# A change to a kernel

A Trainium2 kernel in raw Bass. Each change is traced through the code before it is run; then its result is given, and at the end why.

## The inputs

From the reference program:

~~~python
D_MODEL = 1024
BATCH = 1
SEQ = 256
DEPTH = 2
CTX_LEN = 256
GRID_W = 64
N_MIXERS = 2
N_HEADS = 8
HEAD_DIM = 64
V_DIM = 2 * HEAD_DIM
QK_WIDTH = N_HEADS * 2 * HEAD_DIM
V_WIDTH = N_HEADS * V_DIM
ROPE_THETA = 10000.0
ROPE_PAIRS = HEAD_DIM // 4
N_FOURIER_GROUPS = 4
FOURIER_GROUP = D_MODEL // N_FOURIER_GROUPS
D_FF = 2816
N_MOD = 9
Q_BLOCK = 128
EPS = 1e-6
N_ATTN_LAYERS = (DEPTH + N_MIXERS - 1) // N_MIXERS
N_FOURIER_LAYERS = DEPTH // N_MIXERS
DEPTH_2 = 1
CHUNK = 64
SB_BLOCK = 128
SB_HEADS = 8
SB_HEAD_DIM = 64
SB_WIDTH = SB_HEADS * SB_HEAD_DIM
RET_HEADS = 8
RET_QK_DIM = 64
RET_V_DIM = 128
RET_QK_WIDTH = RET_HEADS * RET_QK_DIM
RET_V_WIDTH = RET_HEADS * RET_V_DIM
IN_COLS = 3 * SB_WIDTH + 2 * RET_QK_WIDTH + 2 * RET_V_WIDTH
N_BRANCHES = 2
ROPE_BASE = 10000.0
N_GROUPS = 4
EXPERTS_PER_GROUP = 4
N_EXPERTS = N_GROUPS * EXPERTS_PER_GROUP
TOP_K_IN_GROUP = 2
D_FF_EXPERT = 512
_drawn_inputs = setup_inputs
def setup_inputs(seed=0):
    out = dict(first_inputs(seed))
    for name, value in second_inputs(seed + 1).items():
        if name != "x":
            out[name + "_2"] = value
    return out
def setup_inputs(seed=0):
    import zlib
    import numpy as np
    out = dict(_drawn_inputs(seed))
    spreads = {}
    factors = {'attn_q_g': 3.68,
     'attn_k_g': 4.026,
     'attn_lam_q1': 3.816,
     'attn_lam_k1': 5.071,
     'attn_lam_q2': 3.929,
     'attn_lam_k2': 8.0,
     'norm_mix_g_2': 2.679,
     'b_gate_2': 6.304,
     'ret_norm_g_2': 5.062,
     'norm_ffn_g_2': 3.184,
     'b_group_router_2': 4.149,
     'b_expert_router_2': 4.061,
     'norm_final_g_2': 2.841}
    for name, (base, spread) in spreads.items():
        noise = np.random.default_rng([zlib.crc32(name.encode()), seed]).standard_normal(out[name].shape)
        drawn = base * np.exp(spread * noise) if base else spread * noise
        out[name] = __import__('jax').numpy.asarray(drawn.astype(out[name].dtype))
    for name, factor in factors.items():
        out[name] = (out[name] * factor).astype(out[name].dtype)
    return out
~~~

## The kernel

This version passes the check below. Parts that the changes do not touch are left out, as marked.

~~~python
from contextlib import ExitStack
import numpy as np
import concourse.bass as bass
from concourse import mybir
F32 = mybir.dt.float32
F32R = mybir.dt.float32r
ALU = mybir.AluOpType
ACT = mybir.ActivationFunctionType
AX_X = mybir.AxisListType.X
P = 128
D = 1024
KD = D // P
SEQ = 256
CTX = 256
BOTH = SEQ + CTX
X_COLS = slice(CTX, BOTH)
# ... lines 17 to 26 left out
MOD_FIRST = 3 * D // MOD_W
# ... lines 28 to 52 left out
IN_GROUP = 4
ONE_BLOCK = 2
EXP_FF = 512
BIG = 1e30
SLOTS = 5 * P
SLOTS_FIRST = 2 * P
RAWS = 8
# ... lines 60 to 64 left out
PAIRS = N_EXPERTS // 2
# ... lines 66 to 69 left out
XG_SLOTS = 4 * P
# ... lines 71 to 131 left out
        at, n = CONST[name]
# ... lines 133 to 148 left out
    before = (i[:, None] < i[None, :]).astype(np.float32)
    put("keep", np.concatenate([before, np.ones((P, P)), before], 1))
    put("first", np.tile(np.array([4.0, 3.0, 2.0, 1.0]), (P, 1)))
# ... lines 152 to 233 left out
def build(nc, t, out):
# ... lines 235 to 239 left out
    with ExitStack() as ctx:
# ... lines 241 to 257 left out
        xs = sb("xs", KD * BOTH)
# ... lines 259 to 289 left out
        rstd = sb("rstd", BOTH)
# ... lines 291 to 320 left out
        A = At(region)
# ... lines 322 to 344 left out
        A = At(region)
        A.at = modw_at
# ... lines 347 to 352 left out
        A = At(region)
# ... lines 354 to 369 left out
        A = At(region)
        uhi = A("uhi", 2 * D, F32R)
        ulo = A("ulo", 2 * D, F32R)
        xghi = A("xghi", KD * XG_SLOTS, F32R)
        xglo = A("xglo", KD * XG_SLOTS, F32R)
# ... lines 375 to 386 left out
        sg_small = sb("sg_small", SEQ, at=rv_at + 4 * (2 * SLOTS))
# ... lines 388 to 394 left out
        def bank(b, n=512, first=0, parts=slice(0, P)):
            return ps[parts, 512 * b + first:512 * b + first + n]
# ... lines 397 to 406 left out
        slot_landed = [sem(f"slot_landed{m}") for m in range(MOD_FIRST)]
# ... lines 408 to 437 left out
        moe_hi = sem("moe_hi")
        moe_lo = sem("moe_lo")
        moe_used = sem("moe_used")
        def x_half(x):
            return x[:, :].rearrange("p (k n) -> p k n", k=KD)[:, :, X_COLS]
        def two(b):
# ... lines 444 to 449 left out
        def tn(name, n=0):
            if name not in TINY:
                TINY[name] = (sum(w for _, w in TINY.values()), n)
            at, n = TINY[name]
            assert n and at + n <= 192, name
            return tiny[:, at:at + n]
        def tn2(name, n=0):
            return tn(name, 2 * n).rearrange("p (h n) -> p h n", h=2)
# ... lines 458 to 460 left out
        def ring(hi_, i):
            j = i % RING
            if j < U:
                return (hi if hi_ else lo)[:, j * SLOT:(j + 1) * SLOT]
            at = (j - U + (0 if hi_ else 2)) * SLOT
            return ring_lo[:, at:at + SLOT]
        def raw_slab(i):
            j = i % RAWS
            return (raw if j < U else raw_more)[:, j % U * SLOT:(j % U + 1) * SLOT]
# ... lines 470 to 479 left out
        def blocks_in(t, b):
            if t == ONE_BLOCK and b == 0:
                return (0,)
            return (((0, 1), (SMALL,)), ((2,), (3,)))[t // IN_GROUP][b]
        def blocks_before(t):
            return 3 * min(t, IN_GROUP) + 2 * max(t - IN_GROUP, 0) - (1 if t > ONE_BLOCK else 0)
        def lows_before(t):
            return 2 * t - (1 if t > ONE_BLOCK else 0)
        def silu_order(t):
            return blocks_in(t, 0) + blocks_in(t, 1)
        def turned_with(t, b):
            return blocks_in(t, b)[::-1]
        def turn_order(t):
            return turned_with(t, 0) + turned_with(t, 1)
# ... lines 494 to 499 stand in the diff
        Y_ORDER = (0, 1, 3, 2)
        def side(b):
            return b % 2
        def gate_of(b):
            return bank(3, SEQ) if b == SMALL else bank(GATE_BANK[b])
        def up_of(b):
            return bank(3, SEQ, SEQ) if b == SMALL else bank(UP_BANK[b])
# ... lines 507 to 523 left out
        def const(name, cols_=None):
            at, n = CONST[name]
            return cst[:, at:at + (n if cols_ is None else cols_)]
        def col(name, k=0):
            at = VEC[name] + k
            return cols[:, at:at + 1]
# ... lines 530 to 545 left out
        def chunk(x, c, width=None, part=slice(0, BOTH)):
            width = width or (NORM_W if x is nhi else BOTH)
            w = (part.stop if part.stop is not None else width) - (part.start or 0)
            return x[:, bass.ds(c * width + (part.start or 0), w)]
# ... lines 550 to 626 left out
        S = {}
# ... lines 628 to 665 left out
        def _(sp):
# ... lines 667 to 727 left out
            def late_units(js):
                for j in js:
# ... lines 730 to 733 left out
                    l, m, dst, landed_, _ = row_unit(MOD_FIRST + j)
                    mod_unit(l, m, dst[:, :], landed_)
            def ffn(name, w_gu, w_d, mods=False, ahead=None):
                at = 0
                for th, size in enumerate(THIRDS):
                    if ahead:
                        ahead(th)
                    r0, rounds, _ = ph[f"{name}.up{th}"]
# ... lines 742 to 757 left out
                    r0, rounds, _ = ph[f"{name}.down{th}"]
# ... lines 759 to 768 left out
            def plain(name, w, c0, nk=KD, after=None):
                r0, rounds, _ = ph[name]
# ... lines 771 to 787 left out
            for i, name in enumerate(("attn_lam_q1", "attn_lam_k1", "attn_lam_q2", "attn_lam_k2")):
                sp.dma_start(lamv[:, 64 * i:64 * i + 64], t[name][0:1, :].to_broadcast([P, 64])).then_inc(S["in_lam"], 16)
# ... lines 790 to 792 left out
            def waves(th):
                if th == 1:
                    sp.wait_ge(evacuated, 4 * ph["l0f2.up0"][0])
                    sp.dma_start(dft[:, :], t["dft"]).then_inc(S["in_dft"], 16)
# ... lines 797 to 800 left out
            for dst, src in ((hhi, edge_hi), (hlo, edge_lo)):
                sp.dma_start(edge_rows(dst).bitcast(F32), src[:, :].bitcast(F32)).then_inc(S["in_dft"], 16)
# ... lines 803 to 821 left out
            sp.dma_start(rbias[:, 0:4], t["b_group_router_2"][0:1, :].to_broadcast([P, 4])).then_inc(S["in_router"], 16)
            sp.dma_start(rbias[:, 4:20], t["b_expert_router_2"][0:1, :].to_broadcast([P, 16])).then_inc(S["in_router"], 16)
# ... lines 824 to 830 left out
            sp.dma_start(gfin[:, :], t["norm_final_g_2"].rearrange("(a n) -> a n", a=1).to_broadcast([P, D])).then_inc(S["in_router"], 16)
            sp.wait_ge(slab_done, U * (ph["wout"][0] + 2))
            experts = {}
            def expert_at(t_, b, ready):
                p = IN_GROUP * rank_of(t_, b) + t_ % IN_GROUP
                sp.wait_ge(S["rt_order"], ready)
                experts[t_, b] = sp.value_load(order[0:1, p:p + 1], min_val=0, max_val=N_GROUPS * IN_GROUP - 1)
            def expert_rows(w, t_, b):
# ... lines 839 to 850 stand in the diff
            for t_ in range(PAIRS):
                for half in range(2):
                    for b in range(2):
                        if half == 0:
# ... lines 855 to 868 left out
        def _(act):
            link_at = [0]
            def link(ins):
                link_at[0] += 1
                ins.then_inc(act_link, 1)
                act.wait_ge(act_link, link_at[0])
            def split_hi(r, u, nk, wait_done=True):
# ... lines 876 to 878 left out
                nc.scalar.activation(hi[:, u * SLOT:u * SLOT + nk * P], raw[:, u * SLOT:u * SLOT + nk * P], ACT.Copy).then_inc(hi_ready, 1)
# ... lines 880 to 1100 left out
            def exps(n):
# ... lines 1102 to 1104 left out
                for c in range(2):
                    ti = 2 * (n % 2) + c
                    nc.scalar.activation(ee[:, ti * BOTH:(ti + 1) * BOTH], bank(4 + ti), ACT.Exp, bias=mx[:, ti:ti + 1],
                                         scale=q_scale(n)[:, c:c + 1], accum_out=rsum[:, ti:ti + 1]).then_inc(S["exp_done"], 1)
# ... lines 1109 to 1189 left out
            def beside(T):
                for c in range(4):
                    if T == SBO_AT[c]:
                        act.wait_ge(S["sbo_done"], c + 1)
                        nc.scalar.activation(chunk(nhi, c, part=X_COLS), bank(6, SEQ), ACT.Copy).then_inc(S["sb_hi"], 1)
                for c in range(4):
                    if T == Z_AT[c]:
# ... lines 1197 to 1201 left out
                        nc.scalar.activation(wk(0), wk(1), ACT.Ln, bias=const("ones", 1)).then_inc(S["sp_done"], 1)
# ... lines 1203 to 1215 left out
                if T == ROOT_AT + 1:
                    act.wait_ge(S["ro_var"], 2)
                    nc.scalar.activation(rstd[:, 0:SEQ], rv_[:, 0:SEQ], ACT.Sqrt).then_inc(S["ro_rstd"], 1)
# ... lines 1219 to 1227 left out
            def ret_hi(h):
                act.wait_ge(S["mix_full"], h + 1)
                nc.scalar.activation(chunk(nhi, h, part=X_COLS), yr[:, h * SEQ:(h + 1) * SEQ], ACT.Copy).then_inc(S["ro_hi"], 1)
# ... lines 1231 to 1234 left out
            def mix_hi(c):
                act.wait_ge(S["gate_raw"], c + 1)
                nc.scalar.activation(chunk(nhi, c, part=slice(0, SEQ)), gates[:, c * SEQ:(c + 1) * SEQ], ACT.Copy).then_inc(S["mix_hi"], 1)
# ... lines 1238 to 1240 left out
            for q in range(4):
                act.wait_ge(S["xt_turned"], q + 1)
                for h in range(2):
                    nc.scalar.activation((hf, sg)[q // 2][:, (2 * q % 4 + h) * SEQ:(2 * q % 4 + h + 1) * SEQ].rearrange("p (k f) -> p k f", k=2), turned_pair(q)[:, :, h], ACT.Square,
                                         accum_out=tn("ss", 8)[:, 2 * q + h:2 * q + h + 1]).then_inc(S["xt_sq"], 1)
                nc.scalar.activation(token_pair(uhi, q), turned_pair(q), ACT.Copy).then_inc(S["xt_hi"], 1)
            act.wait_ge(var_ready, 15)
            nc.scalar.activation(tn("rstd", 2), tn("inv", 2), ACT.Sqrt).then_inc(rstd_ready, 1)
            for h in range(2):
                act.wait_ge(S["rt_max"], h + 1)
                nc.scalar.activation(tn("e", 8)[:, 4 * h:4 * h + 4], lg[:, 20 * h:20 * h + 4], ACT.Exp, bias=tn("negm", 2)[:, h:h + 1],
                                     accum_out=tn("sum", 2)[:, h:h + 1]).then_inc(S["rt_exp"], 1)
            def gather_hi(k, first):
                act.wait_ge(S["g_ps"], (0 if first else KD) + k + 1)
# ... lines 1255 to 1261 stand in the diff
                    if t_:
                        act.wait_ge(S["m_hidden"], blocks_before(t_))
                    else:
                        act.wait_ge(S["ws_ready"], 1)
                    nc.scalar.activation(sg_of(b), gate_of(b), ACT.Silu, scale=wslot[:, 5 * b + 4:5 * b + 5]).then_inc(S["m_silu"], 1)
            def hidden_hi(t_, blocks):
# ... lines 1268 to 1273 stand in the diff
                q = split_no[i]
                act.wait_ge(slot_landed[i % RAWS], 16 * (i // RAWS + 3))
                if q >= RING:
                    act.wait_ge(moe_used, SPLIT[q - RING] + 1)
                nc.scalar.activation(ring(True, q), raw_slab(i), ACT.Copy).then_inc(moe_hi, 1)
            def y_hi(t_, b):
                act.wait_ge(moe_used, down_index(t_, DOWN_SLABS - 1, 0 if b in blocks_in(t_, 0) else 1) + 1)
                for n in range(2):
                    at = side(b) * D + n * 512
                    nc.scalar.activation(uhi[:, at:at + 512], bank(Y_BANK[b] + n), ACT.Copy).then_inc(S["yo_hi"], 1)
# ... lines 1284 to 1290 stand in the diff
            nc.scalar.activation(tn("e2", 2), tn("d", 2), ACT.Exp).then_inc(S["rt_e2"], 1)
            def moe_step(t_, m):
                if t_ == 0 and m == 10:
                    for k in range(KD):
# ... lines 1295 to 1318 left out
            for n in range(2):
                act.wait_ge(moe_used, down_index(PAIRS - 1, DOWN_SLABS - 1, 0) + n)
                nc.scalar.activation(uhi[:, n * 512:(n + 1) * 512], bank(Y_BANK[2] + n), ACT.Copy).then_inc(S["yo_hi"], 1)
            for n in range(2):
                for h in range(2):
                    act.wait_ge(S["x_added"], 2 + 2 * n + h + 1)
                    nc.scalar.activation((hf, sg)[n][:, h * 512:(h + 1) * 512], x_tok[:, h * D + n * 512:h * D + (n + 1) * 512], ACT.Square, scale=ROOT_MEAN,
                                         accum_out=tn("ss", 8)[:, 2 * n + h:2 * n + h + 1]).then_inc(S["xt_sq"], 1)
            act.wait_ge(var_ready, 16)
            nc.scalar.activation(tn("rstd", 2), tn("inv", 2), ACT.Sqrt).then_inc(rstd_ready, 1)
            act.wait_ge(rstd_ready, 9)
            act.wait_ge(S["x_added"], 8)
            nc.scalar.activation(out_t[:, D:2 * D], out_t[:, D:2 * D], ACT.Copy, scale=tn("rstd", 2)[:, 1:2]).then_inc(rstd_ready, 1)
# ... lines 1332 to 1334 left out
        def _(dve):
            link_at = [0]
            def link(ins):
                link_at[0] += 1
                ins.then_inc(dve_link, 1)
                dve.wait_ge(dve_link, link_at[0])
            v = nc.vector
            def split_lo(r, u, nk):
                dve.wait_ge(hi_ready, U * r + u + 1)
                s = slice(u * SLOT, u * SLOT + nk * P)
                v.tensor_tensor(lo[:, s], raw[:, s], hi[:, s].bitcast(F32), ALU.subtract).then_inc(lo_ready, 1)
# ... lines 1346 to 1390 left out
            def late_split(name):
                r0, rounds, _ = ph[name]
# ... lines 1393 to 1457 left out
            def finish_lo(s, k):
                gain, _ = fin_columns(s, k)
# ... lines 1460 to 1624 left out
                v.tensor_scalar(sqsum[:, i * P:(i + 1) * P], const("ident"), rstd[:, i:i + 1], None, ALU.mult).then_inc(x_made, 1)
# ... lines 1626 to 1796 left out
                v.tensor_tensor(root_rows(h).rearrange("p (q n) -> p q n", q=2), const("ident").unsqueeze(1).to_broadcast([P, 2, P]),
                                tr[:, 3 * UNITS + 2 * h:3 * UNITS + 2 * h + 2].unsqueeze(2).to_broadcast([P, 2, P]), ALU.mult).then_inc(S["on_diag"], 1)
# ... lines 1799 to 1954 left out
            def ret_scale(h):
                y = yr[:, h * SEQ:(h + 1) * SEQ]
                dve.wait_ge(S["ro_spread"], h + 1)
                v.scalar_tensor_tensor(out=y, in0=y, scalar=col("ret_norm", h), in1=bank(4 + h % 4, SEQ), op0=ALU.mult, op1=ALU.mult).then_inc(S["ro_scaled"], 1)
# ... lines 1959 to 1963 left out
            def ret_lo(h):
                dve.wait_ge(S["ro_hi"], h + 1)
                v.tensor_tensor(chunk(nlo, h, part=X_COLS), yr[:, h * SEQ:(h + 1) * SEQ], chunk(nhi, h, part=X_COLS).bitcast(F32), ALU.subtract).then_inc(S["ro_lo"], 1)
# ... lines 1967 to 1986 left out
            def mix_lo(c):
                dve.wait_ge(S["mix_hi"], c + 1)
                v.tensor_tensor(chunk(nlo, c, part=slice(0, SEQ)), gates[:, c * SEQ:(c + 1) * SEQ], chunk(nhi, c, part=slice(0, SEQ)).bitcast(F32),
                                ALU.subtract).then_inc(S["mix_lo"], 1)
# ... lines 1991 to 2002 left out
            def pair_lo(q):
                dve.wait_ge(S["xt_hi"], q + 1)
                v.tensor_copy(token_pair(x_tok, q), turned_pair(q))
                v.tensor_tensor(token_pair(ulo, q), turned_pair(q), token_pair(uhi, q).bitcast(F32), ALU.subtract).then_inc(S["xt_lo"], 1)
            def pair_rows(c):
                if c in (3, 5, 7):
                    pair_lo((c - 3) // 2)
            plain("wout", add_to_x(SEQ, lambda c: [1.0]), side=pair_rows)
            def inverse(sums, n):
                dve.wait_ge(S["xt_sq"], n)
                link(v.reduce_sum(tn("mean", 2), sums, AX_X))
# ... lines 2014 to 2027 stand in the diff
            chosen4 = chosen.rearrange("p h (g j) -> p h g j", g=4)
            rows = lg[:, :].rearrange("p (r j) -> p r j", j=4)
            ahead = hf_small[:, 0:120].rearrange("p (r j d) -> p r j d", j=4, d=3)
# ... lines 2031 to 2035 left out
            better = scratch(40)
            better4 = better.rearrange("p (h r j) -> p h r j", h=2, j=4)
# ... lines 2038 to 2042 left out
                ins = v.scalar_tensor_tensor(out=l3[:, h], in0=bank(6 + h, 20), scalar=tn("rstd", 2)[:, h:h + 1], in1=rbias[:, :], op0=ALU.mult, op1=ALU.add)
            link(ins)
            for d in range(1, 4):
                v.tensor_tensor(ahead[:, :, 0:4 - d, d - 1], rows[:, :, d:4], rows[:, :, 0:4 - d], ALU.is_gt)
                ins = v.tensor_tensor(ahead[:, :, 4 - d:4, d - 1], rows[:, :, 0:d], rows[:, :, 4 - d:4], ALU.is_ge)
            link(ins)
            link(v.reduce_sum(better.rearrange("p (r j) -> p r j", j=4), ahead, AX_X))
            link(v.tensor_scalar(group, better4[:, :, 0], 0.5, None, ALU.is_lt))
            for h in range(2):
                ins = v.scalar_tensor_tensor(out=chosen4[:, h], in0=better4[:, h, 1:5], scalar=1.5, in1=group[:, h].unsqueeze(2).to_broadcast([P, 4, 4]),
                                             op0=ALU.is_lt, op1=ALU.mult)
# ... lines 2054 to 2060 stand in the diff
            load_key, least, base, users = scratch(16), tn("least", 4), tn("base", 4), tn("users", 4)
            key_above = scratch(16).rearrange("p (g n) -> p g n", g=4)
            fewest, largest = scratch(16), scratch(16)
            fewest4 = fewest.rearrange("p (g j) -> p g j", g=4)
            counts, loads = bank(1, 4), bank(1, 16, 4).rearrange("p (g j) -> p g j", g=4)
            load_users = scratch(16).rearrange("p (g j) -> p g j", g=4)
            def by_two(x):
                return x.unsqueeze(1).to_broadcast([P, 2] + list(x.shape)[1:])
            v.scalar_tensor_tensor(out=key, in0=counts, scalar=8.0, in1=const("first"), op0=ALU.mult, op1=ALU.add)
# ... lines 2070 to 2080 left out
            v.tensor_copy(order[:, 0:4], tn("now", 4)).then_inc(S["rt_order"], 1)
# ... lines 2082 to 2102 left out
            def place_tokens(a, b):
                for h in range(2):
                    v.tensor_scalar(pmat[:, h * SLOTS + a:h * SLOTS + b], slot_row("iota")[:, a:b], tn("slot", 2)[:, h:h + 1], None,
                                    ALU.is_equal).then_inc(S["rt_place"], 1)
# ... lines 2107 to 2110 left out
            ranked, of_rank = sg_small[:, 160:172].rearrange("p (r g) -> p r g", r=3), sg_small[:, 172:220].rearrange("p (r g j) -> p r g j", r=3, g=4)
            link(v.tensor_tensor(ranked, above.unsqueeze(1).to_broadcast([P, 3, 4]), slot_row("four")[:, 1:4].unsqueeze(2).to_broadcast([P, 3, 4]), ALU.is_equal))
            link(v.tensor_tensor(of_rank, ranked.unsqueeze(3).to_broadcast([P, 3, 4, 4]), fewest4.unsqueeze(1).to_broadcast([P, 3, 4, 4]), ALU.mult))
            for r in range(3):
                ins = v.tensor_tensor(wide_rank(r), of_rank[:, r].rearrange("p g j -> p (g j)").unsqueeze(1).to_broadcast([P, 4, 16]), experts, ALU.mult)
            link(ins)
            link(v.reduce_sum(sg_small[:, 220:232], wide_ranks, AX_X))
            v.tensor_copy(order[:, 4:16], sg_small[:, 220:232]).then_inc(S["rt_order"], 1)
            def gather_lo(k, first):
# ... lines 2120 to 2170 stand in the diff
                link(v.tensor_copy(w, bank(3, 25).rearrange("p (b n) -> p b n", n=5)))
                v.tensor_tensor(w[:, :, 0:4], w[:, :, 0:4], w[:, :, 4:5].to_broadcast([P, 5, 4]), ALU.mult).then_inc(S["ws_ready"], 1)
            def hidden(t_, blocks, used):
                dve.wait_ge(moe_used, used)
                for b in blocks:
# ... lines 2176 to 2178 left out
                    j = 5 * b + t_ % IN_GROUP
                    v.scalar_tensor_tensor(out=hf_of(b), in0=up_of(b), scalar=wslot[:, j:j + 1], in1=sg_of(b), op0=ALU.mult, op1=ALU.mult).then_inc(S["m_hidden"], 1)
            def hidden_lo(t_, blocks):
                for b in blocks:
# ... lines 2183 to 2185 left out
                    v.tensor_tensor(mh_of(1, t_, b), turned_of(b), mh_of(0, t_, b).bitcast(F32), ALU.subtract).then_inc(S["mh_lo_done"], 1)
            def y_lo(b):
                for n in range(2):
                    at = side(b) * D + n * 512
                    dve.wait_ge(S["yo_hi"], y_sent(b, n))
                    v.tensor_tensor(ulo[:, at:at + 512], bank(Y_BANK[b] + n), uhi[:, at:at + 512].bitcast(F32), ALU.subtract).then_inc(S["yo_lo"], 1)
            def small_add(t_):
                dve.wait_ge(moe_used, down_index(t_, DOWN_SLABS - 1, 1) + 1)
# ... lines 2194 to 2248 left out
            v.scalar_tensor_tensor(out=out_t[:, 0:D], in0=x_tok[:, 0:D], scalar=tn("rstd", 2)[:, 0:1], in1=gfin[:, :],
                                   op0=ALU.mult, op1=ALU.mult).then_inc(S["fin_out"], 1)
        @block.tensor
        def _(pe):
# ... lines 2253 to 2264 left out
            def slab(r, u, nk, T, xh, xl, part, first=False):
                n_lo, part_lo = rest_of(T, part)
                ready(r, u, first)
                for k in range(nk):
                    h_, l_ = chunk(xh, k, part=part), chunk(xl, k, part=part_lo)
# ... lines 2270 to 2273 left out
            def first_pair(r, nk, T, xh, xl, part, chunk_ready, first=False):
# ... lines 2275 to 2277 left out
                for k in range(nk):
                    chunk_ready(k)
                    h_, l_ = chunk(xh, k, part=part), chunk(xl, k, part=part_lo)
# ... lines 2281 to 2286 left out
            def rows_pairs(name, T, side=None):
                r0, rounds, _ = ph[name]
                def two_slabs(x, p, k):
                    return x[:, 2 * p * SLOT:2 * (p + 1) * SLOT].rearrange("p (u n) -> p u n", u=2)[:, :, k * P:(k + 1) * P]
                for i in range(rounds):
                    for p in range(2):
                        ready(r0 + i, 2 * p + 1)
                        for b in range(T // P):
                            part = slice(b * P, (b + 1) * P)
                            o = bank(2 * p + b // 2, 2 * P, 2 * P * (b % 2)).rearrange("p (u n) -> p u n", u=2)
                            for k in range(KD):
                                h_, l_ = chunk(nhi, k, part=part), chunk(nlo, k, part=part)
# ... lines 2299 to 2332 left out
            def unit_rows(m):
# ... lines 2334 to 2336 left out
                _, _, w, landed_, at = row_unit(m)
# ... lines 2338 to 2358 left out
            def turn(batch):
# ... lines 2360 to 2364 left out
                for b in range(2):
                    if not rows:
                        l, m, _, _, _ = row_unit(batch_units(batch)[0])
# ... lines 2368 to 2387 left out
            def ffn(name, T, norm, mods=False, squares=None):
                n_up, part_up = (N_COLS_LATE, X_SHIFT) if T == SEQ else (T, tok(T))
                xh, xl = (nhi, nlo) if T == SEQ else (wide_hi, wide_lo)
# ... lines 2391 to 2462 left out
            def chunks(u, ks):
                for k in ks:
                    h_, l_ = chunk(wide_hi, k, part=tok(BOTH)), chunk(wide_lo, k, part=tok(BOTH))
# ... lines 2466 to 2590 left out
            def value_half(i):
# ... lines 2592 to 2601 left out
                for k in range(4 * part, 4 * part + 4):
                    h_, l_ = (chunk(x, k, part=slice(b * P, (b + 1) * P)) for x in (wide_hi, wide_lo))
# ... lines 2604 to 2672 left out
            def wo_pair(u0, k):
# ... lines 2674 to 2678 left out
                h_, l_ = chunk(nhi, k, part=slice(0, SEQ)), chunk(nlo, k, part=slice(0, SEQ))
# ... lines 2680 to 2769 left out
            def beside(T):
# ... lines 2771 to 2801 left out
                if T in ROT_AT:
# ... lines 2803 to 2807 left out
                    for i, x in enumerate((rq, rk)):
                        pe.matmul(bank(4 + i, SEQ), const("rot32"), x[:, j * SEQ:(j + 1) * SEQ], start=True, stop=True).then_inc(S["rot_ps"], 1)
# ... lines 2810 to 2835 left out
                for b in range(HEAD_BATCHES):
                    if T == SPREAD_AT[b]:
# ... lines 2838 to 2841 left out
                        for h in range(b * TILES, (b + 1) * TILES):
                            pe.matmul(bank(4 + h % TILES, SEQ), tile_rows(h), rstd[tile_of(h), 0:SEQ], start=True, stop=True).then_inc(S["ro_spread"], 1)
# ... lines 2844 to 2857 left out
            plain("retout", part=X_COLS, chunk_ready=lambda k: pe.wait_ge(S["ro_lo"], k + 1))
            def chunk_rows(k):
# ... lines 2860 to 2863 left out
                if k % 2 == 0 and q >= 2:
                    pe.wait_ge(S["xt_lo"], q - 1)
                x = chunk(xs, k, part=X_COLS)
                for h in range(2):
                    ins = pe.transpose(turned_pair(q)[:, k % 2, h], x[:, h * P:(h + 1) * P], const("ident"))
                if k % 2:
                    ins.then_inc(S["xt_turned"], 1)
                for h in range(2):
                    ins = pe.matmul(bank(6 + h, 20), x[:, h * P:(h + 1) * P], wr[:, 20 * k:20 * k + 20], start=(k == 0), stop=(k == KD - 1))
                    if k == KD - 1:
                        ins.then_inc(S["rt_ps"], 1)
# ... lines 2875 to 2880 stand in the diff
            pe.matmul(bank(1, 20), ones, sel[:, 0:20], start=True, stop=False)
# ... lines 2882 to 2890 stand in the diff
                    pe.wait_ge(S["g_lo"], k - 3)
                for j, u in enumerate((uhi, ulo)):
                    for h in range(2):
                        ins = pe.matmul(o, u[:, h * D + k * P:h * D + (k + 1) * P], pmat[:, h * SLOTS + n0:h * SLOTS + n0 + n],
                                        start=(j == h == 0), stop=(j == h == 1))
                ins.then_inc(S["g_ps"], 1)
            def turn_places():
                pe.wait_ge(S["rt_place"], 4)
                pe.wait_ge(S["g_lo"], KD - 1)
                for b in range(5):
                    for h in range(2):
                        ins = pe.transpose(ps[:, 4 * 512 + b * SEQ + h * P:4 * 512 + b * SEQ + (h + 1) * P], pmat[:, h * SLOTS + b * P:h * SLOTS + (b + 1) * P].bitcast(F32), const("ident"))
# ... lines 2903 to 2909 stand in the diff
                return raw_slab(i)
# ... lines 2911 to 2928 stand in the diff
                w = slab_whole(i)
                if c == 4:
                    pe.wait_ge(S["m_silu"], blocks_before(t_) + silu_order(t_).index(SMALL) + 1)
                o = gate_of(SMALL) if c < 4 else up_of(SMALL)
# ... lines 2933 to 2937 left out
                ins.then_inc(moe_used, 1)
            def down_slab(t_, c, b_):
                i = down_index(t_, c, b_)
                h_, l_ = slab_split(i)
                e = t_ % IN_GROUP
                for b in blocks_in(t_, b_):
                    xh, xl = (mh_of(n, t_, b)[:, c * P:(c + 1) * P] for n in range(2))
# ... lines 2945 to 2949 left out
                ins.then_inc(moe_used, 1)
            def down_small(t_, c):
# ... lines 2952 to 2957 left out
                ins.then_inc(moe_used, 1)
# ... lines 2959 to 2973 left out
            def scatter_large(h):
                if h == 0:
                    pe.wait_ge(S["yo_lo"], 4)
                    pe.wait_ge(S["ys_added"], IN_GROUP)
# ... lines 2978 to 2983 left out
            def slot_weight_sums():
                pe.wait_ge(S["rt_weights"], 1)
                for b in range(5):
                    for h in range(2):
                        ins = pe.matmul(bank(3, 5, 5 * b), pmat[:, h * SLOTS + b * P:h * SLOTS + (b + 1) * P].bitcast(F32), tn2("w5", 5)[:, h],
# ... lines 2989 to 2999 stand in the diff
                    gather(2 * c + 5, True)
                if c == 2:
                    turn_places()
            slot_weight_sums()
# ... lines 3004 to 3007 left out
            for c in range(4):
                pe.wait_ge(S["g_lo"], KD + 2 * c + 2)
# ... lines 3010 to 3015 left out
            for t_ in range(1, PAIRS):
                for half in range(2):
                    for b in range(2):
                        if half == 0:
                            pe.wait_ge(S["mh_hi_done"], blocks_before(t_) if b else blocks_before(t_ - 1) + (1 if t_ - 1 == ONE_BLOCK else 2))
# ... lines 3021 to 3029 left out
                pe.wait_ge(S["m_silu"], blocks_before(t_) + (1 if t_ == ONE_BLOCK else 2))
# ... lines 3031 to 3044 left out
            for n in range(2):
                for c in range(DOWN_SLABS):
                    h_, l_ = slab_split(down_index(PAIRS - 1, c, 0))
                    xh, xl = (mh_of(j, PAIRS - 1, 2)[:, c * P:(c + 1) * P] for j in range(2))
# ... lines 3049 to 3052 left out
                ins.then_inc(moe_used, DOWN_SLABS - 1 if n == 0 else 1)
# ... lines 3054 to 3082 left out
~~~

## The check

Each version is built for the chip and then run in the instruction-level simulator with its race detector on. The run must end, and the outputs must be finite and agree with the reference within bounds. A version can fail by a data race, a semaphore race, a deadlock, NaN or inf, wrong values, a read of memory that it has not written, or a refusal by the build. The simulator fills memory that was never written with NaN and refuses most reads of bytes that still belong to an earlier tile.

## Change 1, to the kernel above

~~~diff
--- before.py
+++ after.py
@@ -494,6 +494,10 @@
         WHOLE = [up_index(t, c, 1) for t in range(IN_GROUP) for c in range(UP_SLABS)] + [down_index(t, c, 1) for t in range(IN_GROUP) for c in range(DOWN_SLABS)]
         SPLIT = [i for i in range(N_EXPERTS * (UP_SLABS + DOWN_SLABS)) if i not in WHOLE]
         split_no = {i: q for q, i in enumerate(SPLIT)}
+        def parts_before(i):
+            return split_no[i] + (1 if i else 0)
+        def first_bank(k):
+            return (6, 7, 2, 3)[k % 4]
         GATE_BANK = {0: 0, 1: 1, 2: 0, 3: 1, SMALL: 3}
         UP_BANK = {0: 2, 1: 0, 2: 2, 3: 3, SMALL: 3}
         Y_BANK = {0: 4, 1: 6, 2: 4, 3: 6, SMALL: 1}
@@ -839,12 +843,16 @@
                 return w[0].rearrange("e (k p) n -> p e k n", p=P)[:, bass.ds(experts[t_, b], 1)]
             def moe_slab(i, src):
                 if i - RAWS in split_no:
-                    sp.wait_ge(moe_lo, split_no[i - RAWS] + 1)
+                    sp.wait_ge(moe_lo, parts_before(i - RAWS) + 1)
                 elif i >= RAWS:
                     sp.wait_ge(moe_used, i - RAWS + 1)
                 sp.dma_start(raw_slab(i), src).then_inc(slot_landed[i % RAWS], 16)
             def up_load(t_, c, b):
                 w = expert_rows(t["w_exp_gate_2"] if c < 4 else t["w_exp_up_2"], t_, b)
+                if t_ == c == b == 0:
+                    for j, half_landed in enumerate((slot_landed[0], S["in_dft"])):
+                        sp.dma_start(raw_slab(0)[:, j * 512:(j + 1) * 512], w[:, :, j:j + 1].rearrange("p a k n -> p (a k n)")).then_inc(half_landed, 16)
+                    return
                 moe_slab(up_index(t_, c, b), w[:, :, 2 * (c % 4):2 * (c % 4) + 2].rearrange("p a k n -> p (a k) n"))
             def down_load(t_, c, b):
                 moe_slab(down_index(t_, c, b), expert_rows(t["w_exp_down_2"], t_, b)[:, :, c].rearrange("p a n -> p (a n)"))
@@ -1255,7 +1263,7 @@
                 at = k * XG_SLOTS + (0 if first else SLOTS_FIRST)
                 if not first:
                     nc.scalar.activation(xg_small[:, k * HALF:(k + 1) * HALF], bank(4 + k % 4, HALF, SEQ), ACT.Copy, scale=col("norm_ffn", k))
-                nc.scalar.activation(xghi[:, at:at + SEQ], bank(4 + k % 4, SEQ), ACT.Copy, scale=col("norm_ffn", k)).then_inc(S["g_hi"], 1)
+                nc.scalar.activation(xghi[:, at:at + SEQ], bank(first_bank(k) if first else 4 + k % 4, SEQ), ACT.Copy, scale=col("norm_ffn", k)).then_inc(S["g_hi"], 1)
             def silu(t_, blocks, used):
                 act.wait_ge(moe_used, used)
                 for b in blocks:
@@ -1268,6 +1276,13 @@
                 for b in blocks:
                     act.wait_ge(S["m_turned"], blocks_before(t_) + turn_order(t_).index(b) + 1)
                     nc.scalar.activation(mh_of(0, t_, b), turned_of(b), ACT.Copy).then_inc(S["mh_hi_done"], 1)
+            def first_slab_hi():
+                for j in range(2):
+                    act.wait_ge(slot_landed[0], 48)
+                    if j:
+                        act.wait_ge(S["in_dft"], 64)
+                    at = slice(j * 512, (j + 1) * 512)
+                    nc.scalar.activation(ring(True, 0)[:, at], raw_slab(0)[:, at], ACT.Copy).then_inc(moe_hi, 1)
             def moe_split_hi(i):
                 if i not in split_no:
                     return
@@ -1284,7 +1299,7 @@
             for i in range(4):
                 gather_hi(2 * i, True)
                 gather_hi(2 * i + 1, True)
-                moe_split_hi(i)
+                first_slab_hi() if i == 0 else moe_split_hi(i)
             act.wait_ge(S["sm_ps"], 1)
             nc.scalar.activation(smat[:, :], ps[:, 4 * 512:4 * 512 + 5 * SEQ], ACT.Copy).then_inc(S["sm_done"], 1)
             act.wait_ge(S["rt_e2"], 1)
@@ -2014,14 +2029,6 @@
                 link(v.tensor_scalar(tn("mean", 2), tn("mean", 2), 1.0 / D, EPS, ALU.mult, ALU.add))
                 v.reciprocal(tn("inv", 2), tn("mean", 2)).then_inc(var_ready, 1)
             inverse(tn("ss", 8).rearrange("p (q h) -> p h q", h=2), 8)
-            def best(x, out, top):
-                first = const("first").unsqueeze(1).to_broadcast([P, 2, 4])
-                eq, at = tn2("eq", 4), tn2("at", 1)
-                link(v.reduce_max(tn(top, 2), x, AX_X))
-                link(v.tensor_tensor(eq, x, tn2(top, 1).to_broadcast([P, 2, 4]), ALU.is_ge))
-                link(v.tensor_tensor(eq, eq, first, ALU.mult))
-                link(v.reduce_max(tn("at", 2), eq, AX_X))
-                return v.tensor_tensor(out, eq, at.to_broadcast([P, 2, 4]), ALU.is_ge)
             l3 = lg[:, :].rearrange("p (h n) -> p h n", h=2)
             sel = tn("sel", 40).rearrange("p (h n) -> p h n", h=2)
             group, chosen = sel[:, :, 0:4], sel[:, :, 4:20]
@@ -2054,7 +2061,6 @@
             ins.then_inc(S["rt_onehot"], 1)
             link(v.reduce_max(tn("gmax", 2), l3[:, :, 0:4], AX_X))
             v.tensor_scalar(tn("negm", 2), tn("gmax", 2), -1.0, None, ALU.mult).then_inc(S["rt_max"], 2)
-            pair_lo(3)
             dve.wait_ge(S["in_router"], 96)
             dve.wait_ge(S["rt_counts"], 1)
             key, kmax, above, place = tn("key", 4), tn("kmax", 1), tn("above", 4), tn("place", 4)
@@ -2120,51 +2126,68 @@
                 dve.wait_ge(S["g_hi"], (0 if first else KD) + k + 1)
                 at = k * XG_SLOTS + (0 if first else SLOTS_FIRST)
                 at = slice(at, at + SEQ)
-                v.scalar_tensor_tensor(out=xglo[:, at], in0=bank(4 + k % 4, SEQ), scalar=col("norm_ffn", k), in1=xghi[:, at].bitcast(F32),
+                v.scalar_tensor_tensor(out=xglo[:, at], in0=bank(first_bank(k) if first else 4 + k % 4, SEQ), scalar=col("norm_ffn", k), in1=xghi[:, at].bitcast(F32),
                                        op0=ALU.mult, op1=ALU.subtract).then_inc(S["g_lo"], 1)
             def moe_split_lo(i):
                 if i not in split_no:
                     return
                 q = split_no[i]
-                dve.wait_ge(moe_hi, q + 1)
+                dve.wait_ge(moe_hi, parts_before(i) + 1)
                 v.tensor_tensor(ring(False, q), raw_slab(i), ring(True, q).bitcast(F32), ALU.subtract).then_inc(moe_lo, 1)
             for i in range(4):
-                gather_lo(2 * i, True)
-                gather_lo(2 * i + 1, True)
-                moe_split_lo(i)
+                for j in range(2):
+                    gather_lo(2 * i + j, True)
+                    if i == 0:
+                        dve.wait_ge(moe_hi, j + 1)
+                        at = slice(j * 512, (j + 1) * 512)
+                        v.tensor_tensor(ring(False, 0)[:, at], raw_slab(0)[:, at], ring(True, 0)[:, at].bitcast(F32), ALU.subtract).then_inc(moe_lo, 1)
+                if i:
+                    moe_split_lo(i)
                 if i == 1:
+                    pair_lo(3)
+                if i == 2:
                     place_tokens(SLOTS_FIRST, SLOTS)
-            spread = sg_small[:, 64:96].rearrange("p (h j g) -> p h j g", h=2, j=4)
-            link(v.tensor_tensor(spread, l3[:, :, 4:20].rearrange("p h (g j) -> p h j g", g=4), group.unsqueeze(2).to_broadcast([P, 2, 4, 4]), ALU.mult))
-            link(v.reduce_sum(tn2("in", 4), spread, AX_X))
-            link(best(tn2("in", 4), tn2("one", 4), "v1"))
-            link(v.scalar_tensor_tensor(out=tn2("in", 4), in0=tn2("one", 4), scalar=-BIG, in1=tn2("in", 4), op0=ALU.mult, op1=ALU.add))
-            link(best(tn2("in", 4), tn2("two", 4), "v2"))
-            v.tensor_tensor(tn("d", 2), tn("v2", 2), tn("v1", 2), ALU.subtract).then_inc(S["rt_e2"], 1)
+            def by_group(x):
+                return x.rearrange("p h (g j) -> p h j g", g=4)
+            spread, placed = (sg_small[:, at:at + 32].rearrange("p (h j g) -> p h j g", h=2, j=4) for at in (64, 96))
             turned_by = sg_small[:, 0:32].rearrange("p (h j g) -> p h j g", h=2, j=4)
+            chosen_rank, shifted = tn2("chosen_rank", 4), tn2("shifted", 4)
+            one_two = sg_small[:, 160:192].rearrange("p (m h n) -> p m h n", m=2, h=2)
+            first_choice, second_choice = one_two[:, 0], one_two[:, 1]
+            in_group = group.unsqueeze(2).to_broadcast([P, 2, 4, 4])
+            v.tensor_tensor(spread, by_group(l3[:, :, 4:20]), in_group, ALU.mult)
+            v.tensor_tensor(placed, by_group(better.rearrange("p (h n) -> p h n", h=2)[:, :, 4:20]), in_group, ALU.mult)
             for h in range(2):
                 ins = v.tensor_tensor(turned_by[:, h], group[:, h].unsqueeze(1).to_broadcast([P, 4, 4]), fewest.rearrange("p (g j) -> p j g", g=4), ALU.mult)
             link(ins)
-            v.reduce_sum(tn2("shifted", 4), turned_by, AX_X)
+            v.reduce_sum(tn2("in", 4), spread, AX_X)
+            v.reduce_sum(shifted, turned_by, AX_X)
+            link(v.reduce_sum(chosen_rank, placed, AX_X))
+            v.reduce_max(tn("v1", 2), tn2("in", 4), AX_X)
+            for n in range(2):
+                v.tensor_scalar(first_choice[:, :, 4 * n:4 * n + 4], chosen_rank, 0.5, None, ALU.is_lt)
+                ins = v.tensor_scalar(second_choice[:, :, 4 * n:4 * n + 4], chosen_rank, 1.0, None, ALU.is_equal)
+            link(ins)
+            link(v.tensor_tensor(tn2("in", 4), tn2("in", 4), second_choice[:, :, 0:4], ALU.mult))
+            link(v.reduce_sum(tn("v2", 2), tn2("in", 4), AX_X))
+            v.tensor_tensor(tn("d", 2), tn("v2", 2), tn("v1", 2), ALU.subtract).then_inc(S["rt_e2"], 1)
+            turns = sg_small[:, 192:256].rearrange("p (m h j t) -> p m h j t", m=2, h=2, j=4)
+            for j in range(IN_GROUP):
+                at = (j - ONE_BLOCK) % IN_GROUP
+                for m in range(2):
+                    ins = v.tensor_tensor(turns[:, m, :, j], one_two[:, m, :, at:at + 4], shifted[:, :, j:j + 1].to_broadcast([P, 2, 4]), ALU.mult)
+            link(ins)
+            in_turn = sg_small[:, 128:144].rearrange("p (m h t) -> p m h t", m=2, h=2)
+            link(v.reduce_sum(in_turn.rearrange("p m h t -> p (m h) t"), turns.rearrange("p m h j t -> p (m h) t j"), AX_X))
             w5 = tn2("w5", 5)
             dve.wait_ge(S["rt_exp"], 2)
             dve.wait_ge(S["rt_e2"], 2)
+            v.tensor_tensor(in_turn[:, 1], in_turn[:, 1], tn2("e2", 1).to_broadcast([P, 2, 4]), ALU.mult)
             link(v.scalar_tensor_tensor(out=tn("den", 2), in0=tn("e2", 2), scalar=1.0, in1=tn("sum", 2), op0=ALU.add, op1=ALU.mult))
+            v.tensor_tensor(in_turn[:, 0], in_turn[:, 0], in_turn[:, 1], ALU.add)
+            v.tensor_copy(w5[:, :, 4:5], tn2("rstd", 1))
             link(v.reciprocal(tn("g1", 2), tn("den", 2)))
-            link(v.tensor_tensor(tn("g2", 2), tn("g1", 2), tn("e2", 2), ALU.mult))
-            link(v.tensor_tensor(tn2("one", 4), tn2("one", 4), tn2("g1", 1).to_broadcast([P, 2, 4]), ALU.mult))
-            link(v.tensor_tensor(tn2("two", 4), tn2("two", 4), tn2("g2", 1).to_broadcast([P, 2, 4]), ALU.mult))
-            v.tensor_copy(w5[:, :, 4:5], tn2("rstd", 1))
-            twice = tn2("twice", 8)
-            for n in range(2):
-                ins = v.tensor_tensor(twice[:, :, 4 * n:4 * n + 4], tn2("one", 4), tn2("two", 4), ALU.add)
-            link(ins)
-            turns = sg_small[:, 32:64].rearrange("p (h j t) -> p h j t", h=2, j=4)
-            for j in range(IN_GROUP):
-                at = (j - ONE_BLOCK) % IN_GROUP
-                ins = v.tensor_tensor(turns[:, :, j], twice[:, :, at:at + 4], tn2("shifted", 4)[:, :, j:j + 1].to_broadcast([P, 2, 4]), ALU.mult)
-            link(ins)
-            v.reduce_sum(w5[:, :, 0:4], turns.rearrange("p h j t -> p h t j"), AX_X).then_inc(S["rt_weights"], 1)
+            v.tensor_tensor(w5[:, :, 0:4], in_turn[:, 0], tn2("g1", 1).to_broadcast([P, 2, 4]), ALU.mult).then_inc(S["rt_weights"], 1)
             def slot_weights():
                 w = wslot[:, :].rearrange("p (b n) -> p b n", n=5)
                 dve.wait_ge(S["ws_ps"], 1)
@@ -2875,6 +2898,10 @@
             plain("wout", part=slice(0, SEQ), chunk_ready=lambda k: pe.wait_ge(S["mix_lo"], k + 1),
                   side=lambda c: chunk_rows(c - 1) if c else None)
             chunk_rows(KD - 1)
+            def idle(n, b):
+                for _ in range(n):
+                    pe.matmul(bank(b, SEQ), const("ident"), chunk(xs, 0, part=X_COLS), start=True, stop=True)
+            idle(7, 2)
             pe.wait_ge(S["rt_onehot"], 1)
             sel = tn("sel", 40)
             before, ones = const("keep", P), const("ones")
@@ -2882,9 +2909,12 @@
             pe.matmul(bank(1, 20), ones, sel[:, 20:40], start=False, stop=True).then_inc(S["rt_counts"], 1)
             pe.matmul(bank(0, 40), before, sel, start=True, stop=False)
             pe.matmul(bank(0, 20, 20), ones, sel[:, 0:20], start=False, stop=True).then_inc(S["rt_counts"], 1)
+            idle(8, 2)
             def gather(k, first):
                 n0, n = (0, SLOTS_FIRST) if first else (SLOTS_FIRST, SEQ + HALF)
-                o = bank(4 + k % 4, n)
+                o = bank(first_bank(k) if first else 4 + k % 4, n)
+                if first:
+                    pe.wait_ge(S["xt_lo"], k // 2 + 1)
                 if not first:
                     pe.wait_ge(S["g_lo"], max(KD + k - 3, KD))
                 elif k >= 4:
@@ -2903,7 +2933,8 @@
                 ins.then_inc(S["sm_ps"], 1)
             def slab_split(i):
                 q = split_no[i]
-                pe.wait_ge(moe_lo, q + 1)
+                if i:
+                    pe.wait_ge(moe_lo, parts_before(i) + 1)
                 return ring(True, q), ring(False, q)
             def slab_whole(i):
                 pe.wait_ge(slot_landed[i % RAWS], 16 * (i // RAWS + 3))
@@ -2911,18 +2942,28 @@
             def up_slab(t_, c, b_):
                 i = up_index(t_, c, b_)
                 h_, l_ = slab_split(i)
+                def chunk_pair(b, j):
+                    o = gate_of(b) if c < 4 else up_of(b)
+                    k = 2 * (c % 4) + j
+                    xh, xl = (x[:, k * XG_SLOTS + b * P:k * XG_SLOTS + (b + 1) * P] for x in (xghi, xglo))
+                    pe.matmul(o, xh, h_[:, j * 512:(j + 1) * 512], start=(k == 0), stop=False)
+                    pe.matmul(o, xh, l_[:, j * 512:(j + 1) * 512], start=False, stop=False)
+                    return pe.matmul(o, xl, h_[:, j * 512:(j + 1) * 512], start=False, stop=(k == KD - 1))
+                if i == 0:
+                    for j in range(2):
+                        pe.wait_ge(moe_lo, j + 1)
+                        pe.wait_ge(S["g_lo"], j + 1)
+                        for b in blocks_in(t_, b_):
+                            ins = chunk_pair(b, j)
+                    ins.then_inc(moe_used, 1)
+                    return
                 for b in blocks_in(t_, b_):
                     if 2 <= t_ < IN_GROUP + 2 and c == 0 and GATE_BANK[b] == Y_BANK[SMALL]:
                         pe.wait_ge(S["ys_added"], t_ - 1)
                     if c == 4 and b == 1:
                         pe.wait_ge(S["m_silu"], blocks_before(t_) + silu_order(t_).index(0) + 1)
-                    o = gate_of(b) if c < 4 else up_of(b)
                     for j in range(2):
-                        k = 2 * (c % 4) + j
-                        xh, xl = (x[:, k * XG_SLOTS + b * P:k * XG_SLOTS + (b + 1) * P] for x in (xghi, xglo))
-                        pe.matmul(o, xh, h_[:, j * 512:(j + 1) * 512], start=(k == 0), stop=False)
-                        pe.matmul(o, xh, l_[:, j * 512:(j + 1) * 512], start=False, stop=False)
-                        ins = pe.matmul(o, xl, h_[:, j * 512:(j + 1) * 512], start=False, stop=(k == KD - 1))
+                        ins = chunk_pair(b, j)
                 ins.then_inc(moe_used, 1)
             def up_small(t_, c):
                 i = up_index(t_, c, 1)
@@ -2989,11 +3030,13 @@
                                         start=(h == 0), stop=(h == 1))
                 ins.then_inc(S["ws_ps"], 1)
             pe.wait_ge(S["rt_place"], 2)
-            pe.wait_ge(S["xt_lo"], 4)
             for k in range(4):
                 gather(k, True)
+            pe.wait_ge(S["xt_lo"], 3)
+            idle(2, 4)
             for c in range(4):
-                pe.wait_ge(S["g_lo"], 2 * c + 2)
+                if c:
+                    pe.wait_ge(S["g_lo"], 2 * c + 2)
                 up(0, c, 0)
                 if c < 2:
                     gather(2 * c + 4, True)
~~~

### Trace

1. The diff, in order.
 - New helpers: `parts_before(i)` = `split_no[i] + (1 if i else 0)`, and `first_bank(k)` = 6, 7, 2, 3.
 - SP: `moe_slab` waits for `moe_lo` at `parts_before(i - RAWS) + 1`. Slab 0 is loaded as two 512-column DMAs, on `slot_landed[0]` and `S["in_dft"]`.
 - ACT: `gather_hi` reads `first_bank(k)`. `first_slab_hi` makes two increments of `moe_hi`.
 - DVE: `best` goes. `pair_lo(3)` moves to after i == 1, `place_tokens` to i == 2. Slab 0 gets two lo parts. The router weight arithmetic is rewritten in `sg_small` and `tiny`.
 - PE: `idle` matmuls on banks 2 and 4. Gathers wait for `xt_lo`. `slab_split` skips its wait for i = 0. `up_slab` handles i = 0 in halves.

2. Counts of `moe_hi` and `moe_lo`. Slab 0 adds 2, every later split slab adds 1. Slab 1 (`split_no` 1) is complete at 3. `parts_before(1) + 1` = 1 + 1 + 1 = 3, correct. Slab 3 gives 5, correct. For any i > 0 the value is `split_no[i] + 2`, which is the total through that slab. For i = 0 the value is 0 + 0 + 1 = 1, while slab 0 is complete only at 2. Each user of the helper must therefore be checked for argument 0.

3. Users. In `moe_split_lo(i)` the loop replaces the i = 0 call by hand-written halves (`dve.wait_ge(moe_hi, j + 1)`), so 0 is not passed. In `slab_split`, `if i:` guards it, and the PE waits `moe_lo` j + 1 itself. In `moe_slab(i)` the argument is `i - RAWS`. With RAWS = 8 and i = 8 it is 0, and 0 is in `split_no`, since `up_slab` handles i == 0 through `slab_split`. So SP waits `moe_lo >= 1` before loading slab 8.

4. What slab 8 writes: `raw_slab(8)` has j = 8 % 8 = 0, the same bytes as `raw_slab(0)`, all 1024 columns, or both 512-column halves. Who still reads them at `moe_lo` = 1? The DVE order for i = 0 is: `gather_lo(0)`; wait `moe_hi` 1; subtract on columns 0:512 with `moe_lo` to 1; `gather_lo(1)`; wait `moe_hi` 2; subtract reading `raw_slab(0)[:, 512:1024]` with `moe_lo` to 2. The second subtract comes after the increment that SP waits for. The ACT copy of the second half, which waits `slot_landed[0]` 48 and `in_dft` 64, also reads those columns, and its `moe_hi` to 2 marks its end. `moe_lo` = 1 implies only `moe_hi` >= 1.

5. Could another line order SP behind the second half? `expert_at` waits `rt_order`; its printed increments are `order[:, 0:4]` and `order[:, 4:16]`, both issued before the gather loop. Slabs 1 to 7 have negative `i - RAWS`, so they take no wait at all. The half DMA for columns 512:1024 increments `in_dft`, and `moe_slab` never waits for that either, so even the DMA's own write of the second half is not ordered before the write of slab 8. The Trainium skill's DMA page states that two DMAs through the same queue are not ordered and that only the full semaphore count shows landing. Lines 855 to 868 are left out; nothing printed there is known to add a wait. Before the change the wait was `moe_lo >= 1` with a single increment, which covered the whole slab, so that one wait carried the order.

6. The later ring waits: slab 9 waits `parts_before(1) + 1` = 3, correct. Only slot 0's first reuse is short.

7. Half loads: `w[:, :, j:j+1]` is [P, 1, 1, 512], written to 512 columns. `slot_landed[0]` for slab 0 is 16 * (0 + 3) = 48, unchanged. Slab 8 brings it to 64, as its own wait expects. `in_dft` prints 16 + 2 * 16 = 48 and now 64; no printed line adds more.

8. Banks: does the early gather overwrite turned pairs? Gathers 0 to 3 write 6, 7, 2, 3. `turned_pair` is left out, but `idle(2, 4)` after `xt_lo` 3 and the alternation in `chunk_rows` agree with banks 4 and 5. Router results in banks 6 and 7 were read before `rt_onehot`. `turn_places` covers 1280 columns from bank 4, so banks 4, 5 and half of 6. It follows `g_lo` 7 and gather 6's `xt_lo` 4. These close as printed.

9. Deadlock? `gather(6)` waits `xt_lo` 4, from `pair_lo(3)` after DVE i = 1, which needs `g_hi` 4 and `moe_hi` 3, and ACT gives both without gather 6. `place_tokens` at i = 2 needs gathers 4 and 5, issued after `up(0, 0, 0)` and `up(0, 1, 0)` are fed by `moe_lo` 2 and 3 and `g_lo` 4. `turn_places` at c == 2 follows. No cycle.

10. Router arithmetic: `one_two` at 160:192 and `turns` at 192:256 end within the 256 columns of `sg_small`; `placed` ends at 128 and `in_turn` at 144. The old `ranked` region was last read by the `of_rank` product, issued earlier on DVE. `in_turn[:, 1]` is scaled, the link on `den` follows, then the add reads it, then the link on `g1`. The rank test `is_lt 0.5` and `is_equal 1.0` picks first and second. The lifetime of `better`'s scratch is in left-out lines.

11. Weighing: the one fault is the short wait of step 4. The DMA of slab 8 into `raw_slab(0)` has no order against the ACT and DVE reads of columns 512:1024, nor against the write by the second half DMA. It holds on every schedule as a missing edge, whatever the timing. The forecast is a data race in SBUF, with stale or mixed weights only a later consequence.

Verdict before the run: it fails with a data race (chance of passing: 7 in 100).

### Result

The version failed with a data race.

~~~text
RaceCondition: Single-core race (core 0)
WRITE(raw_49) without proper synchronization with prior op READ(raw_49) which is DVE instruction #1724, but this WRITE is only synchronized with DVE instructions through #1722. The current op is SDMA packets on HWDGE queue of SP (qSPDynamicHW) engines 0,1,2,3,4,5,6,7,8,9,10,11,12,13,14,15 (#493 on engine 0).
Prior Instruction I-9233 : DVE TensorTensor wait:S[moe_hi]>=2 out=[dt.float32r@lo_51_set+512:[[4096, 128], [1, 512]]] in=[dt.float32@raw_49_set+512:[[4096, 128], [1, 512]], dt.float32@hi_50_set+512:[[4096, 128], [1, 512]]] op=AluOpType.subtract  update:S[moe_lo]++1
Current Instruction I-1524 :  SP DMACopy wait:S[moe_lo]>=1 out=[dt.float32@raw_49_set:[[4096, 128], [512, 2], [1, 512]], R64[SP_bcreg0_lo:SP_bcreg0_hi]] in=[dt.float32@in_w_exp_up_2_set:R[SP_tmp_1470][[512, 128], [65536, 2], [1, 512]], R64[SP_bcreg0_lo:SP_bcreg0_hi]] queue=qSPDynamicHW mode=Copy oob_is_err=True cce_op=AluOpType.bypass single_packet=False ant_dge_precooked=True  update:S[slot_landed0]+=16
~~~

## Trying a fix

Steps 3 and 4 found this fault: I-1524 is the SP load of slab 8, waiting for moe_lo>=1, and I-9233 is the DVE subtract on raw_49 columns 512:1024, whose own increment brings moe_lo to 2. The reuse wait must count both parts.

~~~diff
--- before.py
+++ after.py
@@ -844,5 +844,5 @@
             def moe_slab(i, src):
                 if i - RAWS in split_no:
-                    sp.wait_ge(moe_lo, parts_before(i - RAWS) + 1)
+                    sp.wait_ge(moe_lo, split_no[i - RAWS] + 2)
                 elif i >= RAWS:
                     sp.wait_ge(moe_used, i - RAWS + 1)
~~~

Slab 8 now waits for moe_lo 2, after both DVE subtracts, which follow both ACT copies and thus both half loads. Later split slabs keep their counts, since parts_before(i) + 1 equals split_no[i] + 2 for them. The two parts need nothing from slab 8, so no cycle arises. The remaining risk is a second fault hidden by the first, in the moved pair_lo(3), the bank reuse or the router scratch whose lines are left out. Chance of passing: 82 in 100.

The patched version passed the check.

The run confirms that waiting for both parts of slab 0 closes the reported race, and that nothing behind it fails the check; the patched version was not run on a chip. The patch cures the fault. It gives up only a load that would start between the two subtracts, which was never safe. `parts_before` still returns 0 for slab 0, so another wait for `parts_before(0) + 1` that is meant to cover the whole slab would repeat the slip.

## Why change 1 failed

A write that reuses a buffer must be ordered after the last read of the bytes that it replaces. Here the increment of the second subtract gives that order, and a wait for `moe_lo` 1 does not count it; the rule follows from the code and the message. Before the change slab 0 had a single increment, after its only subtract, so count 1 was enough.

The missing order is real on a chip: the Trainium skill's overview says engines synchronise only through semaphores. Slab 8's weights could replace slab 0's unread half. Whether timing would expose it: not run.

The trace in hindsight. The verdict before the run was right. Steps 2 to 4 decided it. Step 9 has a false statement: gathers 4 and 5 are issued at c = 0, after `up(0, 0, 0)` alone and before `up(0, 1, 0)`, so they do not need `moe_lo` 3 or `g_lo` 4; its conclusion that there is no cycle is unaffected. The result confirms that the left-out lines of step 5 add no wait that orders this DMA behind the second subtract. Step 8 rested on the unprinted `turned_pair`, step 10 on unprinted scratch, and step 9 on unprinted lines; the patched version keeps all of those lines and passes, which settles them for the simulator only.

To carry over. When one work item of a stream is split into two increments, evaluate every wait threshold for that very item, including the buffer-reuse wait one ring turn later, and check that each reaches the count of the last part that its waiter depends on. A wait that guards one part may stop at that part's count; a wait before the whole buffer is overwritten must cover the last part, unless another wait already gives that order.
